# A change to a kernel

A Trainium2 kernel in raw Bass. Each change is traced through the code before it is run; then its result is given, and at the end why.

## The inputs

From the reference program:

~~~python
D_MODEL = 1024
BATCH = 1
SEQ = 1024
DEPTH = 1
MEM_LEN = 256
D_MIX = D_MODEL
GLA_WIDTH = D_MIX // 2
GLA_HEADS = 4
GLA_DV = GLA_WIDTH // GLA_HEADS
GLA_DK = GLA_DV // 2
GLA_KEY_WIDTH = GLA_HEADS * GLA_DK
GATE_RANK = 16
GATE_TAU = 16.0
CHUNK = 64
CONV_WIDTH = D_MIX - GLA_WIDTH
CONV_KERNEL = 31
IN_SIZES = (GLA_KEY_WIDTH, GLA_KEY_WIDTH, GLA_WIDTH, GLA_WIDTH, GATE_RANK, GATE_RANK, 2 * CONV_WIDTH)
IN_WIDTH = sum(IN_SIZES)
XATTN_HEADS = 4
XATTN_DH = D_MODEL // XATTN_HEADS
N_EXPERTS = 32
TOP_K = 4
D_FF_EXPERT = D_MODEL
SWIGLU_ALPHA = 1.702
SWIGLU_LIMIT = 7.0
MOE_BLOCK = 128
RMS_EPS = 1e-6
LN_EPS = 1e-5
kernel_name = "hybrid_gla_conformer_moe_encoder"
_drawn_inputs = setup_inputs
def setup_inputs(seed: int = 0) -> dict:
    key = jax.random.key(seed)
    ks = jax.random.split(key, 32)
    f32 = jnp.float32
    nrm = lambda k, shape, s: jax.random.normal(k, shape, f32) * s
    L = DEPTH
    return {
        "x": nrm(ks[0], (BATCH, SEQ, D_MODEL), 1.0),
        "mem": nrm(ks[1], (BATCH, MEM_LEN, D_MODEL), 1.0),
        "norm_mix_g": 1.0 + nrm(ks[2], (L, D_MODEL), 0.02),
        "w_in": nrm(ks[3], (L, D_MODEL, IN_WIDTH), D_MODEL ** -0.5),
        "gate_w2_fwd": nrm(ks[4], (L, GATE_RANK, GLA_KEY_WIDTH), GATE_RANK ** -0.5),
        "gate_b_fwd": nrm(ks[5], (L, GLA_KEY_WIDTH), 0.1),
        "gate_w2_bwd": nrm(ks[6], (L, GATE_RANK, GLA_KEY_WIDTH), GATE_RANK ** -0.5),
        "gate_b_bwd": nrm(ks[7], (L, GLA_KEY_WIDTH), 0.1),
        "gla_norm_g": 1.0 + nrm(ks[8], (L, GLA_DV), 0.02),
        "conv_w": nrm(ks[9], (L, CONV_KERNEL, CONV_WIDTH), CONV_KERNEL ** -0.5),
        "conv_b": nrm(ks[10], (L, CONV_WIDTH), 0.02),
        "conv_ln_g": 1.0 + nrm(ks[11], (L, CONV_WIDTH), 0.02),
        "conv_ln_b": nrm(ks[12], (L, CONV_WIDTH), 0.02),
        "w_out": nrm(ks[13], (L, D_MIX, D_MODEL), D_MIX ** -0.5),
        "norm_xattn_g": 1.0 + nrm(ks[14], (L, D_MODEL), 0.02),
        "norm_mem_g": 1.0 + nrm(ks[15], (L, D_MODEL), 0.02),
        "xattn_wq": nrm(ks[16], (L, D_MODEL, D_MODEL), D_MODEL ** -0.5),
        "xattn_wk": nrm(ks[17], (L, D_MODEL, D_MODEL), D_MODEL ** -0.5),
        "xattn_wv": nrm(ks[18], (L, D_MODEL, D_MODEL), D_MODEL ** -0.5),
        "xattn_wo": nrm(ks[19], (L, D_MODEL, D_MODEL), D_MODEL ** -0.5),
        "norm_ffn_g": 1.0 + nrm(ks[20], (L, D_MODEL), 0.02),
        "router_w": nrm(ks[21], (L, D_MODEL, N_EXPERTS), D_MODEL ** -0.5),
        "router_b": nrm(ks[22], (L, N_EXPERTS), 0.01),
        "exp_w_up": nrm(ks[23], (L, N_EXPERTS, D_MODEL, 2 * D_FF_EXPERT), D_MODEL ** -0.5),
        "exp_b_up": nrm(ks[24], (L, N_EXPERTS, 2 * D_FF_EXPERT), 0.02),
        "exp_w_down": nrm(ks[25], (L, N_EXPERTS, D_FF_EXPERT, D_MODEL), D_FF_EXPERT ** -0.5),
        "exp_b_down": nrm(ks[26], (L, N_EXPERTS, D_MODEL), 0.02),
        "final_norm_g": 1.0 + nrm(ks[27], (D_MODEL,), 0.02),
    }
def setup_inputs(seed=0):
    import zlib
    import numpy as np
    out = dict(_drawn_inputs(seed))
    spreads = {}
    factors = {'norm_xattn_g': 4.807,
     'norm_mem_g': 3.534,
     'exp_b_up': 5.799,
     'exp_b_down': 17.812,
     'final_norm_g': 9.719,
     'norm_ffn_g': 3.727,
     'router_b': 6.42}
    for name, (base, spread) in spreads.items():
        noise = np.random.default_rng([zlib.crc32(name.encode()), seed]).standard_normal(out[name].shape)
        drawn = base * np.exp(spread * noise) if base else spread * noise
        out[name] = __import__('jax').numpy.asarray(drawn.astype(out[name].dtype))
    for name, factor in factors.items():
        out[name] = (out[name] * factor).astype(out[name].dtype)
    return out
~~~

## The kernel

This version passes the check below. Parts that the changes do not touch are left out, as marked.

~~~python
from contextlib import ExitStack
import concourse.bass as bass
from concourse import mybir
F = mybir.dt.float32
FR = mybir.dt.float32r
BF = mybir.dt.bfloat16
I32 = mybir.dt.int32
U32 = mybir.dt.uint32
U8 = mybir.dt.uint8
ALU = mybir.AluOpType
ACT = mybir.ActivationFunctionType
X = mybir.AxisListType.X
P = 128
S = 1024
D = 1024
KT = D // P
TT = S // P
# ... lines 18 to 28 left out
XDH = D // XH
E = 32
TOPK = 4
FF = 1024
ALPHA, LIMIT = 1.702, 7.0
RMS_EPS, LN_EPS = 1e-6, 1e-5
Q0, K0, V0, R0 = 0, GK, 2 * GK, 2 * GK + GW
# ... lines 36 to 45 stand in the diff
BASE = 16512
def build(nc, A):
    with ExitStack() as ctx:
        def sb(name, shape, dt, kib):
            return nc.alloc_sbuf_tensor_at(name, shape, dt, offset=BASE + int(kib * KIB))
        def sem(name):
            return ctx.enter_context(nc.semaphore(name))
        arena = ctx.enter_context(nc.sbuf_tensor("arena", [P, 212800], U8))
        assert arena is not None
        PS = ctx.enter_context(nc.psum_tensor("PS", [P, 8, 512], F))
# ... lines 56 to 63 left out
        EX = sb("EX", [P, 2, S], F, 48)
# ... lines 65 to 68 left out
        xres = sb("xres", [P, TT, D], F, 64)
# ... lines 70 to 105 left out
        ones = sb("ones", [P, P], F, 197.5)
        before = sb("before", [P, P], F, 198)
        masks = sb("masks", [P, 7, P], U8, 198.5)
        W2 = sb("W2", [2 * RANK, 2, GK], F, 199.5)
        PV = sb("PV", [P, 64], F, 201.5)
        CWT = sb("CWT", [P, TAPS * CT], F, 201.75)
        ngb = sb("ngb", [P, GDV], F, 202.25)
        st8 = sb("st8", [P, 4, 32], F, 202.75)
# ... lines 114 to 119 left out
        pid = sb("pid", [P, 8], F, 205.5)
        iot = sb("iot", [P, P], F, 206)
# ... lines 122 to 127 left out
        IX = sb("IX", [P, TT, 8], U32, 107.25)
        IXf = sb("IXf", [P, TT, 8], F, 107.5)
        gsum = sb("gsum", [P, 2, TT], F, 107.75)
        OH = sb("OH", [P, TT, TOPK, E], F, 108)
        M = sb("M", [P, TT, E], F, 112)
# ... lines 133 to 142 stand in the diff
        di = sb("di", [P, 3, TT * TOPK], I32, 141)
        df = sb("df", [P, 3, TT * TOPK], F, 141.5)
        Mb = sb("Mb", [P, TT, E], BF, 142)
        onesb = sb("onesb", [P, P], BF, 142.5)
        beforeb = sb("beforeb", [P, P], BF, 142.75)
# ... lines 148 to 157 stand in the diff
        pmi = sb("pmi", [P, 2], I32, 200.6875)
        SEL = sb("SEL", [P, P], BF, 200.75)
        vt = sb("vt", [P, 4, NV], F, 201)
        NRAW, NSPL = 4, 4
        raw = sb("raw", [P, NRAW, 4, 512], F, 0)
# ... lines 163 to 168 left out
        xs = sb("xs", [P, 2, D], F, 160)
        glu = sb("glu", [P, 2, 512], F, 168)
        sgm = sb("sgm", [P, 2, 512], F, 172)
# ... lines 172 to 183 stand in the diff
        s_w2z = sem("w2_zeroed")
        s_pvt = sem("vectors_transposed")
# ... lines 186 to 218 left out
        s_rpar, s_ffg, s_h3s = sem("router_loaded"), sem("final_gain_loaded"), sem("h3_stored")
        s_h3e, s_lgp, s_lg, s_top, s_rt = (
            sem(n) for n in ("h3_turned_out", "logit_product", "logits", "top8", "routing_step"))
        s_gx, s_rk, s_rg, s_oh, s_tm, s_gdt, s_gde, s_bd, s_bdr = (
            sem(n) for n in ("gate_exp", "rank_product", "r_gated", "row_onehot", "token_map_product",
                             "gates_turned", "gates_turned_out", "bias_down_product", "bias_down_added"))
        s_bup, s_tab, s_rmi = sem("bias_parts"), sem("tables_ready"), sem("partition_ids")
        s_raw = [sem(f"expert_chunk_loaded{i}") for i in range(NRAW)]
        s_whi, s_wlv, s_wlp, s_wmm = (sem(n) for n in ("chunk_hi", "chunk_lo_by_vector", "chunk_lo_by_pool",
                                                       "chunk_multiplied"))
        s_idx, s_xsl, s_xt, s_xhi, s_xlo = (sem(n) for n in ("index_column", "tokens_gathered", "tokens_turned",
                                                             "tokens_hi", "tokens_lo"))
        s_bsel, s_g, s_upr, s_sg, s_hid, s_ht, s_hhi, s_hlo = (
# ... lines 232 to 240 stand in the diff
        mem_in = A["mem"][0].rearrange("(t p) d -> p t d", p=P)
        out_v = A["out"][0].rearrange("(t p) d -> p t d", p=P)
# ... lines 243 to 262 left out
        GM, ZB, CB, LG_, LB = 0, 8, 12, 16, 20
# ... lines 264 to 270 left out
        def wait_lo(eng, t, c):
            if c % 3 == 0:
                eng.wait_ge(s_wlp, 4 * t + (c - 3) // 3)
            else:
                eng.wait_ge(s_wlv, 8 * t + (c - 3) - (c - 3) // 3)
        def wait_raw(eng, t, c):
            eng.wait_ge(s_raw[chunk_slot(c, NRAW)], 16 * 12 // NRAW * t + 16 * ((c - 4) // NRAW + 1))
# ... lines 278 to 281 left out
        def _(sp):
            sp.dma_start(mem_tm[:], mem_in).then_inc(norms["m"]["loaded"], 16)
            for i in range(4):
                sp.dma_start(xres[:, 2 * i:2 * i + 2, :], x_in[:, 2 * i:2 * i + 2, :]).then_inc(s_xld[i], 16)
            for g, (w, c0) in enumerate(chunks):
                if 2 <= g < N_IN + NR:
                    last = used[min(g, N_IN + 1) - 2]
                    sp.wait_ge(s_mm[last[0]], last[1])
                elif g >= NR:
                    sp.wait_ge(s_mm[used[g - NR][0]], used[g - NR][1])
                sp.dma_start(ring[:, slot_of[g]], w[:, c0:c0 + 256].rearrange("(k p) n -> p k n", p=P)
# ... lines 293 to 299 stand in the diff
                    sp.dma_start(xres[:], x_in).then_inc(s_xre, 16)
            for t in range(TT):
                sp.wait_ge(norms["z"]["scaled"], t + 1)
                sp.dma_start(h3_dram[P * t:P * (t + 1), :], h3[:, t, :]).then_inc(s_h3s, 16)
            def load_chunk(t, c, e_up, e_dn, fresh=False):
                if not fresh:
                    wait_lo(sp, t, c - NRAW)
                if e_dn is None or c < 8:
                    j = c - 4 if e_dn is None and c >= 4 else c
                    w, e, col = w_up, e_up, UPCOL[j // 2]
                else:
                    j = c - 8
                    w, e, col = w_dn, e_dn, 512 * (j // 2)
                src = w[bass.ds(e, 1), 512 * (j % 2):512 * (j % 2 + 1), col:col + 512]
                sp.dma_start(raw[:, chunk_slot(c, NRAW)], src.rearrange("e (k p) n -> p (e k) n", p=P)
                             ).then_inc(s_raw[chunk_slot(c, NRAW)], 16)
            def expert(t):
                return sp.value_load(VT[0:1, 0, bass.ds(t, 1)], min_val=0, max_val=E - 1)
# ... lines 318 to 325 stand in the diff
                with sp.If(t <= used_):
                    eu, ed, en = expert(t), expert(t - 1), expert(t + 1)
                    for c in range(3, 12):
                        load_chunk(t, c, eu, ed)
                    for c in range(3):
                        load_chunk(t + 1, c, en, ed)
            wait_lo(sp, used_ + 1, 1)
# ... lines 333 to 338 stand in the diff
            for i in range(2):
                sp.wait_ge(s_out[i], 16 * TT // 2)
        @block.gpsimd
        def _(pool):
            nc.gpsimd.memset(ones[:], 1.0).then_inc(s_const, 1)
            nc.gpsimd.memset(W2[:], 0.0).then_inc(s_w2z, 1)
            pool.wait_ge(s_const, 1)
            nc.gpsimd.affine_select(out=ident[:], in_=ones[:], compare_op=ALU.is_equal, fill=0.0, base=0,
                                    pattern=[[-1, P]], channel_multiplier=1).then_inc(s_const, 1)
            nc.gpsimd.affine_select(out=before[:], in_=ones[:], compare_op=ALU.is_gt, fill=0.0, base=0,
# ... lines 349 to 355 stand in the diff
            for c in range(CT):
                nc.gpsimd.memset(u_pad[:, c, 0:PAD], 0.0).then_inc(s_pad, 1)
                nc.gpsimd.memset(u_pad[:, c, PAD + S:UW], 0.0).then_inc(s_pad, 1)
            def w_in_lo(c):
                pool.wait_ge(s_dhi, c + 1)
                nc.gpsimd.tensor_tensor(wiL[:, slot_of[c]], ring[:, slot_of[c]], wiH[c % 2][:].bitcast(F),
                                        ALU.subtract).then_inc(s_dlp, 1)
# ... lines 363 to 384 left out
            for i in (1, 0):
                pool.wait_ge(s_yh, 2 - i)
                two = slice(2 * i, 2 * i + 2)
                nc.gpsimd.tensor_tensor(yL[:, two, :], yT[:, two, :], yH[i][:].bitcast(F), ALU.subtract
# ... lines 389 to 392 left out
                w_out_lo(c)
# ... lines 394 to 399 stand in the diff
            def part(ins):
# ... lines 401 to 406 left out
            for rows in (b1, b2):
                part(nc.gpsimd.tensor_tensor(bstage[rows, :], bstage[rows, :], bup[rows, :], ALU.subtract))
            for rows in (b1, b2):
                part(nc.gpsimd.tensor_copy(bup[rows, :], bstage[rows, :]))
            part(nc.gpsimd.tensor_tensor(bstage[b2, :], bstage[b2, :], bup[b2, :], ALU.subtract))
            part(nc.gpsimd.tensor_copy(bup[b2, :], bstage[b2, :]))
# ... lines 413 to 426 stand in the diff
                                        whi[:, chunk_slot(c, NSPL), :].bitcast(F), ALU.subtract
                                        ).then_inc(s_wlp, 1)
# ... lines 429 to 435 stand in the diff
            pool.wait_ge(s_xt, 1)
# ... lines 437 to 439 left out
            pool.wait_ge(s_xt, 2)
# ... lines 441 to 446 stand in the diff
                        lo_by_pool(t, c)
                    pool.wait_ge(s_xt, t + 2)
# ... lines 449 to 464 stand in the diff
            act.dma_start(gmb[:], A["norm_mix_g"][0].partition_broadcast(P)).then_inc(s_gmb, 16)
# ... lines 466 to 473 left out
            def norm_stats(n, src, tiles):
                N = norms[n]
                for t in range(tiles):
# ... lines 477 to 486 left out
                    nc.scalar.activation(sig[:], src[:, t, :], ACT.Square,
                                         accum_out=st8[:, 0, t:t + 1]).then_inc(N["stats_by_scalar"], 1)
                act.wait_ge(N["stats_by_vector"], 1)
                nc.scalar.activation(st8[:, 2, 0:tiles], st8[:, 1, 0:tiles], ACT.Sqrt).then_inc(N["stats_by_scalar"], 1)
# ... lines 491 to 497 left out
            def drain_memory(groups):
                for n in groups:
                    d = drain("mem", n)
                    dst = kx[:, n, :] if n < 8 else vx[:, n % 2, 256 * ((n - 8) // 2):256 * ((n - 8) // 2 + 1)]
                    nc.scalar.copy(dst, PS[:, 4 + n % 4, 0:256]).then_inc(d, 1)
# ... lines 503 to 507 left out
            def split_w_in(c):
# ... lines 509 to 511 left out
                nc.scalar.copy(wiH[c % 2][:], ring[:, slot_of[c]]).then_inc(s_dhi, 1)
# ... lines 513 to 519 left out
            for th in range(2):
# ... lines 521 to 523 left out
                nc.scalar.copy(gT[:, 512 * th:512 * (th + 1)], PS[0:2 * RANK, n % 8, :]).then_inc(d, 1)
# ... lines 525 to 569 left out
            for c in range(CT):
                act.wait_ge(s_lnv, 12 + c)
                act.wait_ge(s_lnp, 4)
                nc.scalar.activation(o_gla[:, 2 * c:2 * c + 2, :], yT[:, c, :].rearrange("p (a b) -> p a b", a=2),
                                     ACT.Identity, bias=PV[:, LB + c:LB + c + 1],
                                     scale=PV[:, LG_ + c:LG_ + c + 1]).then_inc(s_lna, 1)
            for c in range(CT):
                act.wait_ge(s_lna, 6 + c)
                nc.scalar.activation(yT[:, c, :], yT[:, c, :], ACT.Sigmoid, bias=PV[:, LB + c:LB + c + 1],
                                     scale=PV[:, LG_ + c:LG_ + c + 1]).then_inc(s_lna, 1)
# ... lines 580 to 589 left out
            for p in range(2):
# ... lines 591 to 620 left out
                for n in range(16):
# ... lines 622 to 624 left out
                    nc.scalar.activation(sig[:, P * (n % 8):P * (n % 8 + 1)], PS[:, n % 4, 0:P], ACT.Square,
                                         accum_out=st8[:, 0, GH * w + h:GH * w + h + 1]).then_inc(s_osq, 1)
                    nc.scalar.copy(o_gla[:, w, GDV * h:GDV * (h + 1)], PS[:, n % 4, 0:P]).then_inc(s_oe, 1)
            act.wait_ge(s_ov, 1)
            nc.scalar.activation(st8[:, 2, :], st8[:, 1, :], ACT.Sqrt).then_inc(s_oa, 1)
            split_y(0)
            for b in range(2):
                for c in range(CT):
                    n = 2 * c + b
                    act.wait_ge(s_at, CT * b + c + 1)
                    nc.scalar.copy(aH[:, c, 512 * b:512 * (b + 1)], PS[:, n, :]).then_inc(s_ae, 1)
# ... lines 636 to 640 left out
            def split_wq(c):
# ... lines 642 to 646 left out
                nc.scalar.copy(wqH[c % 2][:], ring[:, slot_of[g_q + c]]).then_inc(s_dhi, 1)
# ... lines 648 to 656 left out
            for n in range(16):
                d = drain("q", n)
                nc.scalar.copy(qxT[:, n // 2, 512 * (n % 2):512 * (n % 2 + 1)], bank_groups(n)).then_inc(d, 1)
# ... lines 660 to 667 left out
            def split_wo(c):
# ... lines 669 to 671 left out
                nc.scalar.copy(woH[c % 2][:], ring[:, slot_of[g_o + c]]).then_inc(s_dhi, 1)
            split_wo(0)
            for h in range(XH):
                for t in range(TT):
# ... lines 676 to 679 left out
                    nc.scalar.activation(pr[:, n % 4, :], score_bank(n), ACT.Exp, bias=smx[:, n % 4, 1:2],
                                         scale=XDH ** -0.5, accum_out=smx[:, n % 4, 2:3]).then_inc(s_pe, 1)
# ... lines 682 to 709 left out
            nc.scalar.activation(Gt[:], Gt[:], ACT.Exp).then_inc(s_gx, 1)
            for b in range(2):
                act.wait_ge(s_gdt, b + 1)
                nc.scalar.copy(GDT[:, 512 * b:512 * (b + 1)], PS[0:E, b, :]).then_inc(s_gde, 1)
            def split_hi(t, c, first=False):
                wait_raw(act, t, c)
                if not first:
# ... lines 717 to 723 stand in the diff
                    for i in range(2):
                        ins = nc.scalar.copy(hi[:, b, 4 * i:4 * i + 4, :].rearrange("p k c -> p (k c)"),
# ... lines 726 to 738 left out
            def expert_sigmoid(t, i, both):
                def one(blocks):
                    act.wait_ge(s_g, 2 * t + i + 1)
                    nc.scalar.activation(sgm[:, 0:blocks, :], glu[:, 0:blocks, :], ACT.Sigmoid, scale=ALPHA
# ... lines 743 to 746 left out
                    one(1)
# ... lines 748 to 765 stand in the diff
            nc.scalar.copy(smx[:, 0, 1:2], st8[:, 0, 0:1]).then_inc(s_yev, 1)
            tokens_hi(0)
            both0 = two_blocks(0)
            for c in range(4, 9):
                split_hi(0, c, first=c < 4 + NSPL)
# ... lines 771 to 779 left out
            with act.Fori(1, NVIS + 1) as t:
                with act.If(t <= used_):
# ... lines 782 to 796 left out
                    split_hi(t + 1, 1)
# ... lines 798 to 811 stand in the diff
            nc.vector.tensor_tensor(xor[:], xor[:], mtmp[:].bitcast(I32), ALU.bitwise_xor).then_inc(s_mask, 1)
            for l, s in enumerate(LEVELS):
                dve.wait_ge(s_mask, 2 * l + 1)
                nc.vector.tensor_scalar(mtmp[:], xor[:], float(2 * s), None, ALU.is_lt).then_inc(s_mask, 1)
# ... lines 816 to 822 left out
            def norm_scale(n, src, tiles, g, dst):
                N = norms[n]
                dve.wait_ge(N["stats_by_scalar"], tiles)
                nc.vector.tensor_scalar(st8[:, 1, 0:tiles], st8[:, 0, 0:tiles], 1.0 / D, RMS_EPS,
                                        ALU.mult, ALU.add).then_inc(N["stats_by_vector"], 1)
                dve.wait_ge(N["stats_by_scalar"], tiles + 1)
                nc.vector.reciprocal(st8[:, 3, 0:tiles], st8[:, 2, 0:tiles]).then_inc(N["stats_by_vector"], 1)
# ... lines 830 to 847 left out
            def split_norm(n, gain, gain_loaded, low_part):
# ... lines 849 to 853 left out
                nc.vector.reciprocal(st8[:, 3, 0:TT], st8[:, 2, 0:TT]).then_inc(N["stats_by_vector"], 1)
# ... lines 855 to 919 left out
            for p in range(2):
# ... lines 921 to 933 left out
                for d, dst in ((0, Bf), (1, Rb)):
                    for w in range(TT):
                        nc.vector.tensor_tensor_scan(out=dst[:, P * w:P * (w + 1)], data0=ones[:],
                                                     data1=EX[:, d, P * w:P * (w + 1)], initial=0.0,
# ... lines 938 to 1067 left out
            def wo_lo(c):
                dve.wait_ge(s_dhi, N_IN + 8 + c + 1)
                nc.vector.tensor_tensor(woL[c % 2][:], ring[:, slot_of[len(chunks) - 4 + c]], woH[c % 2][:].bitcast(F),
                                        ALU.subtract).then_inc(s_dlv, 1)
            def xout_lo(h):
                for b in range(4):
                    dve.wait_ge(s_ax, 4 * h + b + 1)
                    k, cols = 2 * h + b // 2, slice(512 * (b % 2), 512 * (b % 2 + 1))
                    nc.vector.tensor_tensor(oxL[:, k, cols], PS[:, 4 + b, :], oxH[:, k, cols].bitcast(F),
                                            ALU.subtract).then_inc(s_axl, 1)
            wo_lo(0)
            def normalise(n):
                m = smx[:, n % 4, :]
                dve.wait_ge(s_pe, n + 1)
                nc.vector.reciprocal(m[:, 3:4], m[:, 2:3]).then_inc(s_sv, 1)
# ... lines 1083 to 1085 left out
            for h in range(XH):
                for t in range(TT):
# ... lines 1088 to 1092 left out
                    nc.vector.reduce_max(m[:, 0:1], score_bank(n), X).then_inc(s_sv, 1)
# ... lines 1094 to 1109 left out
            nc.vector.reciprocal(st8[:, 3, 0:TT], st8[:, 2, 0:TT]).then_inc(N["stats_by_vector"], 1)
            dve.wait_ge(N["stats_by_vector"], 2)
            dve.wait_ge(s_rpar, 3 * 16)
            def logits(t):
                dve.wait_ge(s_lgp, t + 1)
                nc.vector.tensor_tensor(LG[:, t, :], PS[:, 4 + t % 2, 0:E], rbb[:], ALU.add).then_inc(s_lg, 1)
# ... lines 1116 to 1130 left out
            def step(ins):
                nonlocal rt
                rt += 1
                ins.then_inc(s_rt, 1)
                dve.wait_ge(s_rt, rt)
# ... lines 1136 to 1150 left out
            tA = tmpA[:, 0:TT * TOPK * E].rearrange("p (t k e) -> p t k e", t=TT, k=TOPK)
            for k in range(TOPK):
                step(nc.vector.tensor_tensor(tA[:, :, k, :], OH[:, :, k, :],
                                             Gt[:, :, k:k + 1].broadcast_to([P, TT, E]), ALU.mult))
# ... lines 1155 to 1196 stand in the diff
            tB = tmpA[:, 0:NV * E].rearrange("p (v e) -> p v e", e=E)
# ... lines 1198 to 1224 stand in the diff
            for t in range(TT):
                for b in range(2):
                    n = 2 * t + b
                    dve.wait_ge(s_bd, n + 1)
                    xh = xres[:, t, 512 * b:512 * (b + 1)]
                    nc.vector.tensor_tensor(xh, xh, PS[:, n % 4, :], ALU.add).then_inc(s_bdr, 1)
            dve.wait_ge(s_bdr, 2 * TT)
            def lo_by_vector(t, c):
                dve.wait_ge(s_whi, 12 * t + c - 3)
                nc.vector.tensor_tensor(wlo[:, chunk_slot(c, NSPL), :], raw[:, chunk_slot(c, NRAW), :],
# ... lines 1235 to 1241 stand in the diff
                for b in range(blocks):
                    for i in range(2):
                        ins = nc.vector.tensor_tensor(flat(lo, b, i), PS[:, 4 + 2 * b + i, :],
                                                      flat(hi, b, i).bitcast(F), ALU.subtract)
# ... lines 1246 to 1291 left out
            used_ = dve.value_load(usedb[0:1, 0:1], min_val=1, max_val=NVIS)
# ... lines 1293 to 1310 left out
            with dve.Fori(1, NVIS + 1) as t:
                with dve.If(t <= used_):
# ... lines 1313 to 1325 left out
                    tokens_lo(t + 1)
                    lo_by_vector(t + 1, 1)
# ... lines 1328 to 1357 stand in the diff
            pe.wait_ge(s_const, 2)
            pe.wait_ge(s_par, 10 * 16)
# ... lines 1360 to 1605 left out
            for t in range(TT):
# ... lines 1607 to 1614 left out
                if t:
# ... lines 1616 to 1622 stand in the diff
                for j in range(t):
# ... lines 1624 to 1634 left out
            def down_bias(i):
                if i >= 4:
                    pe.wait_ge(s_bdr, i - 3)
# ... lines 1638 to 1642 left out
            for i in range(4):
# ... lines 1644 to 1652 stand in the diff
                down_bias(i)
# ... lines 1654 to 1660 stand in the diff
                        ins = pe.transpose(PS[:, 4 + 2 * b + k // 4, P * (k % 4):P * (k % 4 + 1)],
                                           src[:, b, P * k:P * (k + 1)], ident[:])
# ... lines 1663 to 1686 left out
            def up(t, both, c0):
                def all_groups(blocks):
                    for i in range(4):
                        if i < 2:
                            if c0 == 0:
                                pe.wait_ge(s_yev, 2 * t - 1 + i)
# ... lines 1693 to 1722 left out
            used_ = pe.value_load(usedb[0:1, 0:1], min_val=1, max_val=NVIS)
# ... lines 1724 to 1756 left out
~~~

## The check

Each version is built for the chip and then run in the instruction-level simulator with its race detector on. The run must end, and the outputs must be finite and agree with the reference within bounds. A version can fail by a data race, a semaphore race, a deadlock, NaN or inf, wrong values, a read of memory that it has not written, or a refusal by the build. The simulator fills memory that was never written with NaN and refuses most reads of bytes that still belong to an earlier tile.

## Change 1, to the kernel above

~~~diff
--- before.py
+++ after.py
@@ -36,10 +36,9 @@
 G0 = R0 + GW
 A0 = G0 + 2 * RANK
 B0 = A0 + CW_
-NBLK = (S * TOPK + E * (P - 1) + P - 1) // P
-NB = 66
 NVIS = (S * TOPK + E * (2 * P - 1)) // (2 * P)
 NV = NVIS + 3
+NB = 2 * NV
 RT_M, RT_GD = 9, 17
 LEVELS = [64, 32, 16, 8, 4, 2, 1]
 KIB = 1024
@@ -133,10 +132,10 @@
         slot0 = sb("slot0", [P, TT, E], F, 113)
         ex1 = sb("ex1", [P, 8, E], F, 114)
         exi = sb("exi", [P, 2, E], I32, 115)
-        tmpA = sb("tmpA", [P, NB * E], F, 116)
+        tmpA = sb("tmpA", [P, NV * E], F, 116)
         tmpC = sb("tmpC", [P, NV * E], F, 168)
         rowhot = sb("rowhot", [P, 2, TOPK, P], F, 125)
-        blkhot = sb("blkhot", [P, TT * TOPK, NB], F, 175)
+        blkhot = sb("blkhot", [P, 2, TOPK, 2, NB], F, 175)
         GD = sb("GD", [P, TT, E], F, 132)
         GDT = sb("GDT", [E, S], F, 133)
         bdn = sb("bdn", [E, D], F, 137)
@@ -148,10 +147,13 @@
         gfb = sb("gfb", [P, D], F, 189)
         bstage = sb("bstage", [P, 2 * FF], F, 152)
         Gt = sb("Gt", [P, TT, TOPK], F, 198.5)
-        rowof = sb("rowof", [P, TT * TOPK], U32, 198.75)
-        TM = sb("TM", [P, NB], U32, 199)
+        row_gate = sb("row_gate", [P, NB], F, 204.5)
+        TS = sb("TS", [P, NB], U32, 205)
+        TG = sb("TG", [P, NB], U32, 203.5)
+        pad_rows = sb("pad_rows", [P, NB], F, 204)
+        idxs = sb("idxs", [P, 2], U32, 198.75)
         EB = sb("EB", [P, NV], F, 199.375)
-        VT = sb("VT", [P, 3, NV], I32, 199.625)
+        VT = sb("VT", [P, 2, NV], I32, 199.625)
         usedb = sb("usedb", [P, 1], I32, 200.5)
         idxc = sb("idxc", [P, 2], U32, 200.5625)
         pmod = sb("pmod", [P, 2], F, 200.625)
@@ -172,12 +174,11 @@
         hid = sb("hid", [P, 2, FF], F, 176)
         bup = sb("bup", [P, 2 * FF], BF, 184)
         yb = sb("yb", [P, 2, D], F, 189)
-        yg = sb("yg", [P, 8, D], F, 0)
         fo = sb("fo", [P, 2, D], F, 32)
         fgb = sb("fgb", [P, D], F, 40)
         sqs = sb("sqs", [P, D], F, 44)
         h3_dram = nc.dram_tensor("h3_scratch", (S, D), F, kind="Internal").ap()
-        ys_dram = nc.dram_tensor("ys_scratch", ((NBLK + 1) * P, D), F, kind="Internal").ap()
+        acc_dram = nc.dram_tensor("acc_scratch", (S + 2 * P, D), F, kind="Internal").ap()
         s_par = sem("params_loaded")
         s_const = sem("constants_built")
         s_mask = sem("masks_built")
@@ -232,9 +233,10 @@
             sem(n) for n in ("bias_selector", "glu_clamped", "up_banks_read", "expert_sigmoid", "hidden",
                              "hidden_turned", "hidden_hi", "hidden_lo"))
         s_yev, s_yst = sem("rows_drained"), sem("rows_stored")
-        s_yg = [sem(f"rows_gathered{i}") for i in range(8)]
-        s_ac, s_fa, s_fv, s_fo = (sem(n) for n in ("row_added", "final_by_scalar", "final_by_vector",
-                                                   "final_scaled"))
+        s_acc, s_six, s_ybz = sem("residual_stored"), sem("scatter_index_column"), sem("rows_zeroed")
+        s_sum = [sem(f"sum_loaded{i}") for i in range(4)]
+        s_fa, s_fv, s_fr, s_fi, s_fo = (sem(n) for n in ("final_squares", "final_means", "final_roots", "final_inverses",
+                                                          "final_scaled"))
         w_in, w_out = A["w_in"][0], A["w_out"][0]
         wq, wk, wv, wo = (A[f"xattn_w{c}"][0] for c in "qkvo")
         x_in = A["x"][0].rearrange("(t p) d -> p t d", p=P)
@@ -293,7 +295,7 @@
                              ).then_inc(s_ring[slot_of[g]], 16)
                 if g == 18 + NR:
                     sp.wait_ge(s_const, 1)
-                    fresh_rows = ys_dram[S * TOPK:(NBLK + 1) * P, :].rearrange("(p b) (r c) -> p (b r) c", p=P, c=P)
+                    fresh_rows = acc_dram[S:S + 2 * P, :].rearrange("(p b) (r c) -> p (b r) c", p=P, c=P)
                     sp.dma_start(fresh_rows, ones[:].unsqueeze(1).broadcast_to(
                         [P, fresh_rows.shape[1], P])).then_inc(s_xre, 16)
                     sp.wait_ge(s_oe, 2 * 16)
@@ -318,8 +320,13 @@
             sp.wait_ge(s_tab, 1)
             used_ = sp.value_load(usedb[0:1, 0:1], min_val=1, max_val=NVIS)
             e0, e1 = expert(0), expert(1)
-            for c in range(4, 12):
-                load_chunk(0, c, e0, None, fresh=c < 4 + NRAW)
+            for c in range(4, 4 + NRAW):
+                load_chunk(0, c, e0, None, fresh=True)
+            for t in range(TT):
+                sp.wait_ge(s_bdr, 2 * (t + 1))
+                sp.dma_start(acc_dram[P * t:P * (t + 1), :], xres[:, t, :]).then_inc(s_acc, 16)
+            for c in range(4 + NRAW, 12):
+                load_chunk(0, c, e0, None)
             for c in range(3):
                 load_chunk(1, c, e1, None)
             with sp.Fori(1, NVIS + 1) as t:
@@ -333,6 +340,10 @@
             wait_lo(sp, used_ + 1, 2)
             wait_lo(sp, used_ + 1, 0)
             sp.dma_start(fgb[:], A["final_norm_g"].partition_broadcast(P)).then_inc(s_ffg, 16)
+            sp.wait_ge(s_yst, 32 * used_ + 32)
+            sums = acc_dram[0:S, :].rearrange("(t p) d -> p t d", p=P)
+            for i in range(4):
+                sp.dma_start(xres[:, 2 * i:2 * i + 2, :], sums[:, 2 * i:2 * i + 2, :]).then_inc(s_sum[i], 16)
             for t in range(TT):
                 sp.wait_ge(s_fo, t + 1)
                 sp.dma_start(out_v[:, t, :], fo[:, t % 2, :]).then_inc(s_out[t % 2], 16)
@@ -349,7 +360,7 @@
                                     pattern=[[1, P]], channel_multiplier=-1).then_inc(s_const, 1)
             nc.gpsimd.iota(xor[:], pattern=[[1, P]], base=0, channel_multiplier=0).then_inc(s_const, 1)
             nc.gpsimd.iota(mtmp[:].bitcast(I32), pattern=[[0, P]], base=0, channel_multiplier=1).then_inc(s_const, 1)
-            nc.gpsimd.iota(pid[:], pattern=[[P, 8]], base=0, channel_multiplier=1,
+            nc.gpsimd.iota(pid[:], pattern=[[P, 8]], base=1, channel_multiplier=1,
                            allow_small_or_imprecise_dtypes=True).then_inc(s_const, 1)
             nc.gpsimd.iota(iot[:], pattern=[[1, P]], base=0, channel_multiplier=0,
                            allow_small_or_imprecise_dtypes=True).then_inc(s_const, 1)
@@ -394,6 +405,8 @@
             pool.wait_ge(s_mm["o"], 32)
             nc.gpsimd.memset(onesb[:], 1.0).then_inc(s_rmi, 1)
             nc.gpsimd.tensor_copy(beforeb[:], before[:]).then_inc(s_rmi, 1)
+            nc.gpsimd.iota(pad_rows[:], pattern=[[0, NV], [P, 2]], base=S + 1, channel_multiplier=1,
+                           allow_small_or_imprecise_dtypes=True).then_inc(s_rmi, 1)
             pool.wait_ge(s_bld, 4 * 16)
             b0, b1, b2 = (slice(E * i, E * (i + 1)) for i in range(3))
             bp = 0
@@ -413,14 +426,26 @@
             pool.wait_ge(s_rt, 1)
             nc.gpsimd.iota(pmi[:], pattern=[[0, 2]], base=0, channel_multiplier=1).then_inc(s_rmi, 1)
             def index_columns(t):
-                b0 = pool.value_load(VT[0:1, 1, bass.ds(t, 1)], min_val=0, max_val=NBLK - 1)
-                nc.gpsimd.tensor_copy(idxc[:], TM[:, bass.ds(b0, 2)]).then_inc(s_idx, 1)
+                pool.wait_ge(s_tab, 1)
+                nc.gpsimd.tensor_copy(idxc[:], TG[:, bass.ds(2 * t, 2)]).then_inc(s_idx, 1)
                 pool.wait_ge(s_idx, t + 1)
             def gather():
                 for b in range(2):
                     nc.gpsimd.indirect_dma_start(xs[:, b, :], None, h3_dram,
                                                  bass.IndirectOffsetOnAxis(ap=idxc[:, b:b + 1], axis=0)
                                                  ).then_inc(s_xsl, 16)
+            def scatter(t, first=False):
+                if not first:
+                    pool.wait_ge(s_yev, 2 * t + 4)
+                    pool.wait_ge(s_yst, 32 * t + 32)
+                pool.wait_ge(s_tab, 1)
+                nc.gpsimd.tensor_copy(idxs[:], TS[:, bass.ds(2 * t, 2)]).then_inc(s_six, 1)
+                pool.wait_ge(s_acc, 16 * TT)
+                pool.wait_ge(s_six, 1 if first else t + 2)
+                nc.gpsimd.tensor_tensor(pmod[:, 0:1], pmod[:, 0:1], pmod[:, 1:2], ALU.mult)
+                for b in range(2):
+                    nc.gpsimd.indirect_dma_start(acc_dram, bass.IndirectOffsetOnAxis(ap=idxs[:, b:b + 1], axis=0),
+                                                 yb[:, b, :], None, compute_op=ALU.add).then_inc(s_yst, 16)
             def lo_by_pool(t, c):
                 pool.wait_ge(s_whi, 12 * t + c - 3)
                 nc.gpsimd.tensor_tensor(wlo[:, chunk_slot(c, NSPL), :], raw[:, chunk_slot(c, NRAW), :],
@@ -429,7 +454,7 @@
             pool.wait_ge(s_tab, 1)
             pool.wait_ge(s_h3s, 16 * TT)
             used_ = pool.value_load(usedb[0:1, 0:1], min_val=1, max_val=NVIS)
-            nc.gpsimd.memset(yb[:], 0.0).then_inc(s_yst, 1)
+            nc.gpsimd.memset(yb[:], 0.0).then_inc(s_ybz, 1)
             index_columns(0)
             gather()
             lo_by_pool(0, 6)
@@ -441,6 +466,8 @@
             index_columns(2)
             lo_by_pool(1, 0)
             gather()
+            pool.wait_ge(s_ybz, 1)
+            scatter(NV - 1, first=True)
             with pool.Fori(1, NVIS + 1) as t:
                 with pool.If(t <= used_):
                     for c in (3, 6, 9):
@@ -449,16 +476,7 @@
                     index_columns(t + 2)
                     lo_by_pool(t + 1, 0)
                     gather()
-            pool.wait_ge(s_yst, 16 * used_ + 1)
-            wait_lo(pool, used_ + 1, 0)
-            wait_lo(pool, used_ + 1, 2)
-            nc.gpsimd.tensor_tensor(pmod[:, 0:1], pmod[:, 0:1], pmod[:, 1:2], ALU.mult)
-            for i in range(TT * TOPK):
-                if i >= 8:
-                    pool.wait_ge(s_ac, i - 7)
-                nc.gpsimd.indirect_dma_start(yg[:, i % 8, :], None, ys_dram[0:NBLK * P, :],
-                                             bass.IndirectOffsetOnAxis(ap=rowof[:, i:i + 1], axis=0)
-                                             ).then_inc(s_yg[i % 8], 16)
+                    scatter(t - 1)
         @block.scalar
         def _(act):
             act.wait_ge(s_w2z, 1)
@@ -717,7 +735,7 @@
                     wait_multiplied(act, t, c - NSPL)
                 nc.scalar.copy(whi[:, chunk_slot(c, NSPL), :], raw[:, chunk_slot(c, NRAW), :]).then_inc(s_whi, 1)
             def two_blocks(t):
-                return act.value_load(VT[0:1, 2, bass.ds(t, 1)], min_val=0, max_val=1)
+                return act.value_load(VT[0:1, 1, bass.ds(t, 1)], min_val=0, max_val=1)
             def turned_hi(turned, t, hi, blocks, done):
                 act.wait_ge(turned, t + 1)
                 for b in range(blocks):
@@ -748,18 +766,15 @@
             def drain_rows(t, i, both):
                 def one(blocks):
                     wait_multiplied(act, t, 9 + 2 * i)
-                    act.wait_ge(s_yst, 16 * t - 15)
+                    act.wait_ge(s_yst, 32 * t)
                     for b in range(blocks):
-                        ins = nc.scalar.copy(yb[:, b, 512 * i:512 * (i + 1)], PS[:, 2 * i + b, :])
+                        ins = nc.scalar.activation(yb[:, b, 512 * i:512 * (i + 1)], PS[:, 2 * i + b, :], ACT.Identity,
+                                                   scale=row_gate[:, bass.ds(2 * t - 2 + b, 1)])
                     ins.then_inc(s_yev, 1)
                 with act.If(both >= 1):
                     one(2)
                 with act.Else():
                     one(1)
-            def store_rows(t):
-                b0 = act.value_load(VT[0:1, 1, bass.ds(t, 1)], min_val=0, max_val=NBLK - 1)
-                act.dma_start(ys_dram[bass.ds(b0 * P, 2 * P), :].rearrange("(b p) d -> p b d", p=P), yb[:]
-                              ).then_inc(s_yst, 16)
             act.wait_ge(s_tab, 1)
             used_ = act.value_load(usedb[0:1, 0:1], min_val=1, max_val=NVIS)
             nc.scalar.copy(smx[:, 0, 0:1], st8[:, 0, 0:1]).then_inc(s_yev, 1)
@@ -798,14 +813,18 @@
                     drain_rows(t, 1, both_last)
                     hidden_hi(t, both)
                     split_hi(t + 1, 2)
-                    act.wait_ge(s_yev, 2 * t + 2)
-                    store_rows(t - 1)
+            def root_by_scalar(t):
+                act.wait_ge(s_fv, t + 1)
+                nc.scalar.activation(st8[:, 2, t:t + 1], st8[:, 1, t:t + 1], ACT.Sqrt).then_inc(s_fr, 1)
             for t in range(TT):
-                act.wait_ge(s_ac, TOPK * (t + 1))
+                act.wait_ge(s_sum[t // 2], 16)
+                if t:
+                    act.wait_ge(s_fa, t)
                 nc.scalar.activation(sqs[:], xres[:, t, :], ACT.Square, accum_out=st8[:, 0, t:t + 1]
                                      ).then_inc(s_fa, 1)
-                act.wait_ge(s_fv, 2 * t + 1)
-                nc.scalar.activation(st8[:, 2, t:t + 1], st8[:, 1, t:t + 1], ACT.Sqrt).then_inc(s_fa, 1)
+                if t:
+                    root_by_scalar(t - 1)
+            root_by_scalar(TT - 1)
         @block.vector
         def _(dve):
             dve.wait_ge(s_const, 5)
@@ -1155,42 +1174,33 @@
             step(nc.vector.tensor_reduce(GD[:], tA.rearrange("p t k e -> p t e k"), X, ALU.add))
             assert rt == RT_GD
             dve.wait_ge(s_rk, 2)
-            nblk, pend, pstb, pst, nvis, vend, vst, first = (ex1[:, i, :] for i in range(8))
-            step(nc.vector.tensor_scalar(exi[:, 0, :], PS[:, 7, 0:E], float(P - 1), None, ALU.add))
-            step(nc.vector.tensor_scalar(exi[:, 1, :], exi[:, 0, :], 7, None, ALU.arith_shift_right))
-            step(nc.vector.tensor_copy(nblk, exi[:, 1, :]))
-            step(nc.vector.tensor_tensor_scan(out=pend, data0=ones[:, 0:E], data1=nblk, initial=0.0,
-                                              op0=ALU.mult, op1=ALU.add))
-            step(nc.vector.tensor_tensor(pstb, pend, nblk, ALU.subtract))
-            step(nc.vector.tensor_scalar(pst, pstb, float(P), None, ALU.mult))
-            step(nc.vector.tensor_scalar(exi[:, 0, :], exi[:, 1, :], 1.0, None, ALU.add))
-            step(nc.vector.tensor_scalar(exi[:, 1, :], exi[:, 0, :], 1, None, ALU.arith_shift_right))
+            pst, nvis, vend, vst, rows_end = (ex1[:, i, :] for i in range(5))
+            step(nc.vector.tensor_scalar(exi[:, 0, :], PS[:, 7, 0:E], float(2 * P - 1), None, ALU.add))
+            step(nc.vector.tensor_scalar(exi[:, 1, :], exi[:, 0, :], 8, None, ALU.arith_shift_right))
             step(nc.vector.tensor_copy(nvis, exi[:, 1, :]))
             step(nc.vector.tensor_tensor_scan(out=vend, data0=ones[:, 0:E], data1=nvis, initial=0.0,
                                               op0=ALU.mult, op1=ALU.add))
             step(nc.vector.tensor_tensor(vst, vend, nvis, ALU.subtract))
-            step(nc.vector.scalar_tensor_tensor(out=first, in0=vst, scalar=-2.0, in1=pstb, op0=ALU.mult,
-                                                op1=ALU.add))
+            step(nc.vector.tensor_scalar(pst, vst, float(2 * P), None, ALU.mult))
+            step(nc.vector.tensor_tensor(rows_end, PS[:, 7, 0:E], pst, ALU.add))
             step(nc.vector.tensor_tensor(slot0[:], PS[:, 6, 0:TT * E].rearrange("p (t e) -> p t e", e=E),
                                          pst.unsqueeze(1).broadcast_to([P, TT, E]), ALU.add))
             for k in range(TOPK):
                 step(nc.vector.tensor_tensor(tA[:, :, k, :], OH[:, :, k, :], slot0[:], ALU.mult))
             step(nc.vector.tensor_reduce(df[:, 0, :], tA.rearrange("p t k e -> p (t k) e"), X, ALU.add))
-            step(nc.vector.tensor_copy(rowof[:], df[:, 0, :]))
             step(nc.vector.tensor_copy(di[:, 0, :], df[:, 0, :]))
             step(nc.vector.tensor_scalar(di[:, 1, :], di[:, 0, :], 7, None, ALU.arith_shift_right))
             step(nc.vector.tensor_scalar(di[:, 2, :], di[:, 0, :], P - 1, None, ALU.bitwise_and))
             step(nc.vector.tensor_copy(df[:, 1:3, :], di[:, 1:3, :]))
-            step(nc.vector.tensor_tensor(blkhot[:], iot[:, 0:NB].unsqueeze(1).broadcast_to([P, TT * TOPK, NB]),
-                                         df[:, 1, :].unsqueeze(2).broadcast_to([P, TT * TOPK, NB]), ALU.is_equal))
-            nc.vector.tensor_tensor(blkhot[:].rearrange("p (t k) b -> p t (k b)", t=TT),
-                                    blkhot[:].rearrange("p (t k) b -> p t (k b)", t=TT),
-                                    pid[:].unsqueeze(2).broadcast_to([P, TT, TOPK * NB]), ALU.mult
-                                    ).then_inc(s_oh, 1)
             for t in range(TT):
                 ks = slice(TOPK * t, TOPK * (t + 1))
                 if t >= 2:
                     dve.wait_ge(s_tm, t - 1)
+                ids, gates = blkhot[:, t % 2, :, 0, :], blkhot[:, t % 2, :, 1, :]
+                step(nc.vector.tensor_tensor(ids, iot[:, 0:NB].unsqueeze(1).broadcast_to([P, TOPK, NB]),
+                                             df[:, 1, ks].unsqueeze(2).broadcast_to([P, TOPK, NB]), ALU.is_equal))
+                step(nc.vector.tensor_tensor(gates, ids, Gt[:, t, :].unsqueeze(2).broadcast_to([P, TOPK, NB]), ALU.mult))
+                nc.vector.tensor_scalar(ids, ids, pid[:, t:t + 1], None, ALU.mult).then_inc(s_oh, 1)
                 nc.vector.tensor_tensor(rowhot[:, t % 2], iot[:].unsqueeze(1).broadcast_to([P, TOPK, P]),
                                         df[:, 2, ks].unsqueeze(2).broadcast_to([P, TOPK, P]),
                                         ALU.is_equal).then_inc(s_oh, 1)
@@ -1198,27 +1208,30 @@
             visit = iot[:, 0:NV]
             over_v = lambda ap: ap.unsqueeze(1).broadcast_to([P, NV, E])
             over_e = lambda ap: ap.unsqueeze(2).broadcast_to([P, NV, E])
-            ve, vb, vp, v2 = (vt[:, i, :] for i in range(4))
+            ve, vb, v2 = (vt[:, i, :] for i in range(3))
             step(nc.vector.tensor_tensor(tB, over_v(vend), over_e(visit), ALU.is_le))
             step(nc.vector.tensor_reduce(ve, tB, X, ALU.add))
             step(nc.vector.tensor_scalar(ve, ve, float(E - 1), None, ALU.min))
             tC = tmpC[:, 0:NV * E].rearrange("p (v e) -> p v e", e=E)
             step(nc.vector.tensor_tensor(tC, over_v(iot[:, 0:E]), over_e(ve), ALU.is_equal))
-            for src, dst_ in ((first, vb), (pend, vp)):
-                step(nc.vector.tensor_tensor(tB, tC, over_v(src), ALU.mult))
-                step(nc.vector.tensor_reduce(dst_, tB, X, ALU.add))
-            step(nc.vector.scalar_tensor_tensor(out=vb, in0=visit, scalar=2.0, in1=vb, op0=ALU.mult, op1=ALU.add))
-            step(nc.vector.scalar_tensor_tensor(out=v2, in0=vb, scalar=1.0, in1=vp, op0=ALU.add, op1=ALU.is_lt))
-            step(nc.vector.tensor_scalar(vb, vb, float(NBLK - 1), None, ALU.min))
-            step(nc.vector.tensor_copy(VT[:, 0:2, :], vt[:, 0:2, :]))
-            step(nc.vector.tensor_copy(VT[:, 2, :], v2))
+            step(nc.vector.tensor_tensor(tB, tC, over_v(rows_end), ALU.mult))
+            step(nc.vector.tensor_reduce(vb, tB, X, ALU.add))
+            step(nc.vector.scalar_tensor_tensor(out=vb, in0=visit, scalar=-2.0 * P, in1=vb, op0=ALU.mult, op1=ALU.add))
+            step(nc.vector.tensor_scalar(v2, vb, float(P), None, ALU.is_gt))
+            step(nc.vector.tensor_copy(VT[:, 0, :], ve))
+            step(nc.vector.tensor_copy(VT[:, 1, :], v2))
             step(nc.vector.tensor_copy(usedb[:], vend[:, E - 1:E]))
-            dve.wait_ge(s_rmi, 3)
+            dve.wait_ge(s_rmi, 4)
             step(nc.vector.tensor_scalar(pmi[:, 0:1], pmi[:, 0:1], E - 1, None, ALU.bitwise_and))
             step(nc.vector.tensor_copy(pmod[:, 0:1], pmi[:, 0:1]))
             step(nc.vector.tensor_scalar(EB[:], ve, pmod[:, 0:1], None, ALU.is_equal))
             dve.wait_ge(s_tm, TT)
-            step(nc.vector.tensor_copy(TM[:], PS[:, 4, 0:NB]))
+            step(nc.vector.scalar_tensor_tensor(out=pad_rows[:], in0=PS[:, 4, 0:NB], scalar=0.0, in1=pad_rows[:],
+                                                op0=ALU.is_equal, op1=ALU.mult))
+            step(nc.vector.scalar_tensor_tensor(out=TS[:], in0=PS[:, 4, 0:NB], scalar=-1.0, in1=pad_rows[:],
+                                                op0=ALU.add, op1=ALU.add))
+            step(nc.vector.tensor_scalar(TG[:], TS[:], float(S - 1), None, ALU.min))
+            step(nc.vector.tensor_copy(row_gate[:], PS[:, 4, NB:2 * NB]))
             def bias_selector(t):
                 nc.vector.tensor_scalar(SEL[:], ones[:], EB[:, bass.ds(t, 1)], None, ALU.mult).then_inc(s_bsel, 1)
             nc.vector.tensor_copy(pmod[:, 1:2], pmod[:, 0:1]).then_inc(s_tab, 1)
@@ -1235,7 +1248,7 @@
                                         whi[:, chunk_slot(c, NSPL), :].bitcast(F), ALU.subtract
                                         ).then_inc(s_wlv, 1)
             def two_blocks(t):
-                return dve.value_load(VT[0:1, 2, bass.ds(t, 1)], min_val=0, max_val=1)
+                return dve.value_load(VT[0:1, 1, bass.ds(t, 1)], min_val=0, max_val=1)
             def turned_lo(t, split, hi, lo, blocks, done):
                 dve.wait_ge(split, t + 1)
                 flat = lambda ap, b, i: ap[:, b, 4 * i:4 * i + 4, :].rearrange("p k c -> p (k c)")
@@ -1328,30 +1341,20 @@
                     hidden_lo(t, both)
                     lo_by_vector(t + 1, 2)
             def final(t):
-                dve.wait_ge(s_fv, 2 * t + 2)
+                dve.wait_ge(s_fr, t + 1)
+                nc.vector.reciprocal(st8[:, 3, t:t + 1], st8[:, 2, t:t + 1]).then_inc(s_fi, 1)
+                dve.wait_ge(s_fi, t + 1)
                 if t >= 2:
                     dve.wait_ge(s_out[t % 2], 16 * (t // 2))
                 nc.vector.scalar_tensor_tensor(out=fo[:, t % 2, :], in0=xres[:, t, :], scalar=st8[:, 3, t:t + 1],
                                                in1=fgb[:], op0=ALU.mult, op1=ALU.mult).then_inc(s_fo, 1)
-            def root(t):
-                dve.wait_ge(s_fa, 2 * t + 1)
+            dve.wait_ge(s_ffg, 16)
+            for t in range(TT):
+                dve.wait_ge(s_fa, t + 1)
                 nc.vector.tensor_scalar(st8[:, 1, t:t + 1], st8[:, 0, t:t + 1], 1.0 / D, RMS_EPS, ALU.mult,
                                         ALU.add).then_inc(s_fv, 1)
-                dve.wait_ge(s_fa, 2 * t + 2)
-                nc.vector.reciprocal(st8[:, 3, t:t + 1], st8[:, 2, t:t + 1]).then_inc(s_fv, 1)
-            dve.wait_ge(s_ffg, 16)
-            for t in range(TT):
-                for k in range(TOPK):
-                    i = TOPK * t + k
-                    dve.wait_ge(s_yg[i % 8], 16 * (i // 8 + 1))
-                    if k:
-                        dve.wait_ge(s_ac, i)
-                    nc.vector.scalar_tensor_tensor(out=xres[:, t, :], in0=yg[:, i % 8, :], scalar=Gt[:, t, k:k + 1],
-                                                   in1=xres[:, t, :], op0=ALU.mult, op1=ALU.add).then_inc(s_ac, 1)
                 if t:
-                    root(t - 1)
                     final(t - 1)
-            root(TT - 1)
             final(TT - 1)
         @block.tensor
         def _(pe):
@@ -1616,7 +1619,7 @@
                     router(t - 1)
             router(TT - 1)
             pe.wait_ge(s_rt, RT_M)
-            pe.wait_ge(s_rmi, 2)
+            pe.wait_ge(s_rmi, 3)
             for t in range(TT):
                 o = PS[:, 6, E * t:E * (t + 1)]
                 ins = pe.matmul(o, beforeb[:], Mb[:, t, :], start=True, stop=(t == 0))
@@ -1644,9 +1647,10 @@
                 down_bias(i)
             pe.wait_ge(s_lg, TT)
             for t in range(TT):
-                pe.wait_ge(s_oh, t + 2)
+                pe.wait_ge(s_oh, 2 * t + 2)
                 for k in range(TOPK):
-                    ins = pe.matmul(PS[:, 4, 0:NB], rowhot[:, t % 2, k, :], blkhot[:, TOPK * t + k, :],
+                    ins = pe.matmul(PS[:, 4, 0:2 * NB], rowhot[:, t % 2, k, :],
+                                    blkhot[:, t % 2, k].rearrange("p a b -> p (a b)"),
                                     start=(t == 0 and k == 0), stop=(t == TT - 1 and k == TOPK - 1))
                 ins.then_inc(s_tm, 1)
             for i in range(4, 2 * TT):
@@ -1654,7 +1658,7 @@
             pe.wait_ge(s_tab, 1)
             pe.wait_ge(s_bup, 8)
             def two_blocks(t):
-                return pe.value_load(VT[0:1, 2, bass.ds(t, 1)], min_val=0, max_val=1)
+                return pe.value_load(VT[0:1, 1, bass.ds(t, 1)], min_val=0, max_val=1)
             def turn(src, blocks, done):
                 for b in range(blocks):
                     for k in range(KT):
~~~

### Trace

1. Hunks in order.
- Constants: `NB = 2 * NV` replaces 66; `NBLK` is gone.
- Buffers: `tmpA`, `blkhot`, `row_gate`, `TS`, `TG`, `pad_rows`, `idxs`, and `VT` with 2 rows. `yg`, `rowof` and `TM` are gone. `acc_dram` replaces `ys_dram`.
- Semaphores: `s_acc`, `s_six`, `s_ybz`, `s_sum`, `s_fa`, `s_fv`, `s_fr`, `s_fi`.
- SP: ones into 256 pad rows, residual stores, reload of `xres` after the visits.
- Pool: `pid` base 1, the `pad_rows` iota, `scatter`, and its call in the loop; the gather tail is removed.
- Act: gate as scale in `drain_rows`, `store_rows` removed, new final squares and roots.
- DVE: 256-row padding, id and gate maps, tables, shorter final.
- PE: `s_rmi` 3, `s_oh` 2t+2, a matmul over 2*NB columns.

2. Sizes. NVIS = (4096 + 32*255)//256 = 12256//256 = 47, NV = 50, NB = 100. `iot[:, 0:NB]` fits in 128. The map writes 200 fp32 columns of bank 4, under 512. `tmpA` is 1600*4 = 6400 B from 116, ending at 122.25, before `rowhot` at 125; tA needs 1024 elements. `blkhot` is 2*4*2*100*4 = 6400 B, less than the old 8448. The four 400 B tables sit at 203.5, 204, 204.5 and 205 and do not overlap one another; `st8` ends at 203.25 and `pid` starts at 205.5. Lines 114 to 119, which may name other tenants there, are left out.

3. Table values. A real row holds id+1, so `TS` = id+1-1+0 = id. An empty row gives 0-1+(S+1+128b+p) = 1024+128b+p, at most 1279, and `acc_dram` has 1280 rows. `TG` clips to 1023. In one visit the real rows belong to one expert, and a token names an expert once; pad rows differ by b and p. So the two scatters of a visit name distinct rows, which the Trainium skill's DMA page demands of concurrent accumulates. Whether the detector resolves rows or takes the whole tensor is not visible.

4. Map production. For t=0, `ids` is stepped, `gates` is stepped, then the in-place multiply raises `s_oh` to 1 and rowhot to 2; PE waits 2. For t=7 PE waits 16. For t>=2 DVE waits `s_tm` t-1, freeing slot t%2. `pid[:, t:t+1]` holds 128t+p+1. Slots and counts agree.

5. `s_rmi`: onesb 1, beforeb 2, pad_rows 3, pmi 4. PE waits 3 and DVE waits 4 before reading `pmi`; pad_rows is older on Pool. It is read in `TS` after that wait. Closed by `dve.wait_ge(s_rmi, 4)`.

6. Scatter counts. The first call gives `s_six` 1 and `s_yst` 32. Loop t=1 calls scatter(0): it waits `s_yev` 4 and `s_yst` 32, then `s_six` 2. Act starts with two increments and adds two per trip, so 4 is reached by `drain_rows(1, 1)`. At t=20: `s_yev` 42, `s_yst` 640, `s_six` 21. After trip t, `s_yst` is 32t+32, and SP waits 32*used_+32. Act's wait of 32t before writing `yb` covers the earlier scatter's reads. Only the full sum of both DMAs meets each wait.

7. Does Pool waiting at the loop's end hang? Before that wait it has already issued lo chunks 3, 6, 9 and `lo_by_pool(t + 1, 0)` and the gather. Act's drain needs chunk 11 multiplied and the former scatter, both available. At start, `s_acc` needs 16*TT = 128: SP stores after `s_bdr`, whose producers, DVE and PE `down_bias`, come before their `s_tab` work. No cycle in the printed lines.

8. Stale second block. With one block, `yb[:, 1]` keeps old finite data, or the memset zeros; its indices are pad rows, initialised with ones. `row_gate` on pads is 0. Expert output is unaffected.

9. Final part. SP reloads `xres` after the `s_yst` wait; the residual stores that read it are behind `s_acc`, which Pool waited for before scattering. `fo` and `sqs` lie in low addresses but are written only after `s_sum`. Square t waits `s_fa` t; root t-1 waits `s_fv` t; DVE's `final(t-1)` waits `s_fr` t. The order is square 0, square 1, root 0, and so on: no cycle. Act's wait on `s_sum` orders DVE's read of `xres` through `s_fa`.

10. The line carried into `scatter`: `nc.gpsimd.tensor_tensor(pmod[:, 0:1], pmod[:, 0:1], pmod[:, 1:2], ALU.mult)`. In the old code it ran once after the loop. Now it runs once before the loop and once per visit, in place. Does the value stay bounded? `pmod[:, 0:1]` starts at p & 31, between 0 and 31, and `pmod[:, 1:2]` is a copy. After k calls column 0 holds r^(k+1). Nothing printed rewrites column 0 between calls.

11. How large is k? k = 1 + used_, used_ = sum of ceil(count/256) over experts. 4096 rows make at least 16 visits; with 32 experts averaging 128 rows, each nonempty expert makes at least one. `router_b` is 0.01 times 6.42, about 0.064, against logits scaled by about 3.7, so empty experts are improbable and used_ is 32 or more. For r = 31, the fp32 limit 3.4e38 lies between 31^25 (about 1.9e37) and 31^26 (about 6e38). Twenty-five calls, that is trip 24, already overflow. At k = 33, r = 14 gives 14^34, about 9e38, so every residue from 14 up becomes inf.

12. Does anyone read the inf? `EB` was computed by a completed `step` before `s_tab`; no printed later line reads `pmod` except this multiply. The outputs would therefore be right. However, an inf is written to SBUF and read again by the next call, an inf on the way. Zero partitions stay 0*0, and inf times a positive r stays inf, so no NaN. How strictly the simulator tests intermediates is not printed, yet the check names NaN or inf as a failure.

13. Ordering of that multiply: the next call's in-place read follows its `s_six` wait on a later Pool copy. Each Q7 core serves its own partitions, so no core reads another's result. No cross-core hazard.

14. Weighing. Counts, indices, buffer reuse and the final handshake close. Possible but unproven: a conservative detector over the two unordered accumulates of a visit, and hidden tenants near 203.5 to 205.4 KiB. The overflow of `pmod` follows from the printed code and the expected routing on any schedule, near the 25th scatter. The forecast is an inf on the way, with a pass if only outputs are tested for it; the riskiest access would then be the accumulate, closed by `pool.wait_ge(s_yst, 32 * t + 32)`.

Verdict before the run: it produces NaN or inf (chance of passing: 40 in 100).

### Result

The version produced NaN or inf.

~~~text
NonfiniteError: pmod_159 has 4 nonfinite elements, 3.125%
~~~

## Trying a fix

Steps 10 and 11 found this. The message's `pmod_159` is the column that `scatter` multiplies in place; 4 elements of its 128, 3.125%, are the partitions with residue 31. At call 25 they need 31^26, beyond fp32, while 30^26, about 2.5e38, stays finite.

~~~diff
--- before.py
+++ after.py
@@ -443,5 +443,5 @@
                 pool.wait_ge(s_acc, 16 * TT)
                 pool.wait_ge(s_six, 1 if first else t + 2)
-                nc.gpsimd.tensor_tensor(pmod[:, 0:1], pmod[:, 0:1], pmod[:, 1:2], ALU.mult)
+                nc.gpsimd.tensor_tensor(pmod[:, 0:1], pmod[:, 1:2], pmod[:, 1:2], ALU.mult)
                 for b in range(2):
                     nc.gpsimd.indirect_dma_start(acc_dram, bass.IndirectOffsetOnAxis(ap=idxs[:, b:b + 1], axis=0),
~~~

Both inputs are now column 1, which the printed lines write only once, before `s_tab` is raised. Each call therefore writes the same square, at most 961, whatever the number of visits. The instruction, its place and all semaphore counts stay. The stop came near trip 24, so later trips, the reload of `xres` and the final norm are untested, and so are the compared values. Those, with the two unordered accumulates of one visit, are the remaining risk. Chance of passing: 80 in 100.

The patched version passed the check.

The run confirms that the feedback was the fault and that every trip run from 24 on, the reload of `xres` and the final norm pass; the patched version was not run on a chip. It does not say whether concurrent accumulates in general are safe. The patch cures the growth, adds no wait and gives up no overlap or part of the change. The product is still unused, so removing the line, which no run tried, is the other place to mend.

## Why change 1 failed

The rule comes from the check and the message: a nonfinite intermediate that is read again can fail a version even where no output reads it. Before the change a single execution after the loop kept the largest value at 31^2 = 961. On a chip the printed code reads the inf only in this same multiply, `EB` being finished earlier, so only the checker objects; not run.

The trace in hindsight. Steps 10 and 11 decided it: the growth with the call count and the trip of the overflow recount correctly. Step 12 left open whether intermediates are tested; the message settles that they are.

One false step: step 7 says the producers of `s_bdr`, "DVE and PE `down_bias`, come before their `s_tab` work". The Vector adds that raise `s_bdr` stand after the copy that raises `s_tab`. Only PE's `down_bias` precedes its `s_tab` wait, and no cycle follows.

Step 11's visit count rested on a guess about routing, and step 2 on left-out lines for hidden tenants. The pair behind step 14's first doubt, the two accumulates of one visit, stands unchanged in the patched version, which passed.

To carry over. When a change makes an instruction that reads its own earlier output run once per trip of a loop, write its value as a function of the call count (for a multiply, a power) and compare the largest value with the dtype's limit, even if no output reads it.
